# A change to a kernel

A Trainium2 kernel in raw Bass. Each change is traced through the code before it is run; then its result is given, and at the end why.

## The inputs

From the reference program:

~~~python
D_MODEL = 1024
BATCH = 1
SEQ = 256
DEPTH = 2
A_HEADS = 16
A_KV_HEADS = 4
A_HEAD_DIM = 64
A_REP = A_HEADS // A_KV_HEADS
IDX_HEADS = 8
IDX_DIM = 64
IDX_TOPK_MAX = 256
Q_BLOCK = 128
A_Q = A_HEADS * A_HEAD_DIM
A_KV = A_KV_HEADS * A_HEAD_DIM
A_IN = A_Q + 2 * A_KV + IDX_HEADS * IDX_DIM + IDX_DIM + IDX_HEADS
A_SPLITS = (A_Q, A_Q + A_KV, A_Q + 2 * A_KV, A_Q + 2 * A_KV + IDX_HEADS * IDX_DIM,
            A_Q + 2 * A_KV + IDX_HEADS * IDX_DIM + IDX_DIM)
B_HEADS = 4
B_DK = D_MODEL // 2 // B_HEADS
B_DV = D_MODEL // B_HEADS
B_GATE_RANK = 16
B_GATE_TAU = 16.0
B_CHUNK = 64
B_QK = B_HEADS * B_DK
B_V = B_HEADS * B_DV
B_IN = 2 * B_QK + 2 * B_V + B_GATE_RANK
B_SPLITS = (B_QK, 2 * B_QK, 2 * B_QK + B_V, 2 * B_QK + 2 * B_V)
D_FF = 4 * D_MODEL
ROPE_THETA = 500000.0
ROT_DIM = A_HEAD_DIM // 4
LN_EPS = 1e-5
RMS_EPS = 1e-6
DN_ALPHA = (2 * DEPTH) ** 0.25
DN_BETA = (8 * DEPTH) ** -0.25
N_A_LAYERS = (DEPTH + 1) // 2
N_B_LAYERS = DEPTH // 2
DEPTH_2 = 1
def setup_inputs(seed=0):
    out = dict(first_inputs(seed))
    for name, value in second_inputs(seed + 1).items():
        if name != "x":
            out[name + "_2"] = value
    return out
def setup_inputs(seed=0):
    import zlib
    import numpy as np
    out = dict(_drawn_inputs(seed))
    spreads = {}
    factors = {'b_b_a': 4.426,
     'b_g_norm': 8.0,
     'b_fgt_2': 32.856,
     'lam_q1_2': 4.431,
     'lam_k1_2': 3.186,
     'lam_k2_2': 2.822,
     'diff_norm_2': 2.768,
     'b_glu_2': 7.302,
     'conv_dw_b_2': 3.971,
     'conv_ln_g_2': 2.797,
     'conv_ln_b_2': 8.0,
     'b_gate_2': 8.0,
     'ffn_dw_b_2': 3.892}
    for name, (base, spread) in spreads.items():
        noise = np.random.default_rng([zlib.crc32(name.encode()), seed]).standard_normal(out[name].shape)
        drawn = base * np.exp(spread * noise) if base else spread * noise
        out[name] = __import__('jax').numpy.asarray(drawn.astype(out[name].dtype))
    for name, factor in factors.items():
        out[name] = (out[name] * factor).astype(out[name].dtype)
    return out
~~~

## The kernel

This version passes the check below. Parts that the changes do not touch are left out, as marked.

~~~python
import numpy as np
import concourse.bass as bass
from concourse import mybir
from concourse.alu_op_type import AluOpType as ALU
from contextlib import ExitStack
P = 128
S = 256
D = 1024
DB = D // P
RING = 4
UT = 16
UW = UT * P
# ... lines 13 to 45 left out
def plan():
    job, last, n = {}, {}, [0]
    def add(name, i=0, unit=None, banks=1):
        job[name, i] = n[0]
        n[0] += banks
        if unit:
            last[U0[unit] + i] = n[0] - 1
    def units(name, count, banks=1):
        for i in range(count):
            add(name, i, name, banks)
    def norm(name, mean=False):
        if mean:
            add(name + "_mean")
        add(name + "_sq"); add(name + "_rstd")
    units("iq", 2); add("ik"); add("iw"); add("rope", 0); add("rope", 1); add("rope", 2)
    units("k", 1); units("v", 1); add("rope", 3)
    for i in range(6):
        add("idx", i)
# ... lines 64 to 69 stand in the diff
            units(f"up{layer}{half}", 8); units(f"dn{layer}{half}", 8)
        norm(f"ln{2 * layer + 1}", True)
        if layer == 0:
            units("gq", 2); units("gk", 2); add("alow"); add("gate_a", 0); add("gate_a", 1)
            units("gv", 4)
            for l in range(7):
# ... lines 76 to 102 left out
JOB, LAST = plan()
# ... lines 104 to 141 left out
def build(nc, units_d, x_d, mem_d, pos_d, vec_d, const_d, narrow_a_d, narrow_b_d, narrow_f_d, w_a2_d, b_fgt_d, lam_d, out_d):
# ... lines 143 to 146 left out
    with ctx:
        def sem(name):
            return ctx.enter_context(nc.semaphore(name))
        def sbuf(name, shape, dt=f32, where=ctx):
            return where.enter_context(nc.sbuf_tensor(name, shape, dt))
# ... lines 152 to 169 left out
        ident, ones = const("ident"), const("ones", 0, P)
        lg = [sbuf(f"lg{i}", [P, 2, S]) for i in range(2)]
        pr = [sbuf(f"pr{i}", [P, 2, S]) for i in range(2)]
        pT = [sbuf(f"pT{i}", [P, 4, P]) for i in range(2)]
        nmax = sbuf("nmax", [P, 2, 2])
        rsum = sbuf("rsum", [P, 2, 2])
        rinv = sbuf("rinv", [P, 2])
        squares_of = pr + lg
        def stage(*tensors):
# ... lines 179 to 189 stand in the diff
            ("sqr0", [P, 2, S]), ("sqr1", [P, 2, S]))
        relu, sqr = [relu0, relu1], [sqr0, sqr1]
        narrow_b, w_a2, alow, gqT, gkT, gv_tok, rgate, gtmp, bcum, decay, qk, attnT, state1, state2 = stage(
            ("narrow_b", [P, DB, 16]), ("w_a2", [16, 512]), ("alow", [16, S]), ("gqT", [P, 4, S]), ("gkT", [P, 4, S]),
            ("gv_tok", [P, 2, D]), ("rgate", [P, 8, S]), ("gtmp", [P, 4, S]), ("bcum", [P, 4, S]), ("decay", [P, 4, S]),
            ("qk", [P, 8, S]), ("attnT", [P, 8, 64]), ("state1", [P, 4, S]), ("state2", [P, 4, S]))
        attnD = z[:, 4:8, :].rearrange("p a (b s) -> p (a b) s", s=P)
        state = [bcum, state1, state2]
        (narrow_f, aqT, gate, fqT, fkT, fv_tok, upad, conv, scpad, sgate, mtmp0, mtmp1, bhi, blo, lamv, lamt, fgt, fc,
         bfg) = stage(
            ("narrow_f", [P, DB, 8]), ("aqT", [P, 4, S]), ("gate", [P, 8, S]), ("fqT", [P, 4, S]), ("fkT", [P, 4, S]),
# ... lines 201 to 207 left out
        memT, xkT, xv_tok, xqT = stage(
            ("memT", [P, DB, S]), ("xkT", [P, 4, S]), ("xv_tok", [P, 2, 512]), ("xqT", [P, 4, S]))
        gh, gl, fpad0, fpad1, fconv, fth, fy = stage(
# ... lines 211 to 213 left out
        lin = [ctx.enter_context(nc.psum_tensor(f"lin{i}", [P, 2, S], f32)) for i in range(RING)]
        att = [ctx.enter_context(nc.psum_tensor(f"att{i}", [P, 512], f32)) for i in range(4)]
        raw_full = [sem(f"raw_full{i}") for i in range(RING)]
        hi_ready = sem("hi_ready")
        lo_ready = sem("lo_ready")
        job_done = sem("job_done")
        evac = [sem(f"evac{i}") for i in range(RING)]
        x_loaded, consts_loaded, vec_loaded = sem("x_loaded"), sem("consts_loaded"), sem("vec_loaded")
        pos_loaded, narrow_a_loaded, gla_loaded = sem("pos_loaded"), sem("narrow_a_loaded"), sem("gla_loaded")
        mix_loaded, mem_loaded, out_stored = sem("mix_loaded"), sem("mem_loaded"), sem("out_stored")
        split_hi, split_lo = sem("split_hi"), sem("split_lo")
        reduced, trig = sem("reduced"), sem("trig")
        roped, kswapped = sem("roped"), sem("kswapped")
# ... lines 227 to 232 stand in the diff
        softplus = sem("softplus")
        gr_tanh, lvl_arg, lvl_exp, lvl_qk, attn_acc = sem("gr_tanh"), sem("lvl_arg"), sem("lvl_exp"), sem("lvl_qk"), sem("attn_acc")
        state_psum, state_ready = sem("state_psum"), sem("state_ready")
        kd_ready, q_decayed, gla_squared, gla_y = sem("kd_ready"), sem("q_decayed"), sem("gla_squared"), sem("gla_y")
        fg_soft, fc_ready = sem("fg_soft"), sem("fc_ready")
        lam_dot, lam_exp = sem("lam_dot"), sem("lam_exp")
        ya_squared, b_y, b_hi, b_lo = sem("ya_squared"), sem("b_y"), sem("b_hi"), sem("b_lo")
        mixed, conv_done, conv_normed, conv_tanh = sem("mixed"), sem("conv_done"), sem("conv_normed"), sem("conv_tanh")
        ff_conv, ff_tanh, ff_y, ff_hi, ff_lo = sem("ff_conv"), sem("ff_tanh"), sem("ff_y"), sem("ff_hi"), sem("ff_lo")
        dve_step, act_step = sem("dve_step"), sem("act_step")
# ... lines 243 to 248 left out
        SPLIT = counts([(e, 4) for e in ("x", "ao", "mlp0", "gla", "go", "mlp1", "mix", "out", "mem", "xq")] + [("xo", 2), ("ffn", 4)])
# ... lines 250 to 264 left out
        def evacuated(eng, j, g=None):
            eng.wait_ge(evac[j % RING], per(j // RING + 1, g, 1))
        def filled(eng, j, g=None):
            eng.wait_ge(job_done, per(j + 1, g, RING))
        class Chain:
            def __init__(self, eng, s):
                self.eng, self.sem, self.n, self.g, self.step = eng, s, 0, None, 0
            def link(self, ins):
                ins.then_inc(self.sem, 1)
                self.n += 1
                self.eng.wait_ge(self.sem, per(self.n, self.g, self.step))
            def enter(self, g, step):
                self.g, self.step, self.first = g, step, self.n
# ... lines 278 to 286 stand in the diff
        def att_blocks(u):
# ... lines 288 to 300 stand in the diff
        def free_after(u, kinds):
            return u - 1 if u and UNITS_ATT[u][0] in kinds and UNITS_ATT[u - 1][0] in kinds else u
        block = ctx.enter_context(nc.Block())
        @block.sync
        def _(sp):
            def load(u):
# ... lines 307 to 320 left out
        def _(pe):
            mm = nc.tensor.matmul
            def bank(j, g=None):
                if j >= RING:
                    evacuated(pe, j - RING, g)
                return lin[j % RING]
# ... lines 327 to 334 left out
            def unit_up(u, j, g=None):
# ... lines 336 to 340 left out
                last.then_inc(job_done, 1)
            def unit_first(u, j, event, g=None):
# ... lines 343 to 349 left out
                last.then_inc(job_done, 1)
            def unit_down(u, j, first, g=None):
# ... lines 352 to 357 left out
                last.then_inc(job_done, 1)
            def unit_tok(u, j):
                arrived(u)
                o = bank(j)
                for t in range(2):
                    for k in range(DB):
                        at = slice(t * P, (t + 1) * P)
                        last = three(o[:, t, :], (xh[:, k, at], xl[:, k, at]), tile(u, 2 * k, 2), k == 0, k == DB - 1)
                last.then_inc(job_done, 1)
            def unit_wide(u, j, a):
                arrived(u)
                for b in range(2):
# ... lines 370 to 373 left out
                    last.then_inc(job_done, 1)
# ... lines 375 to 391 left out
            def square_sum(name, blocks=DB):
                o = bank(JOB[name + "_sq", 0])
                for c in range(blocks // 2):
                    added = c in PAIRS.get(name, ())
                    if added:
                        pe.wait_ge(paired, PAIRED[name] + PAIRS[name].index(c) + 1)
# ... lines 398 to 401 left out
                last.then_inc(job_done, 1)
            def spread(name, i=0, heads=1):
                pe.wait_ge(inv_ready, INV[name] + 1)
                o = bank(JOB[name + "_rstd", i])
                for n in range(heads):
                    for t in range(2):
                        col = 2 * (i * heads + n) + t
                        last = mm(o[:, n, t * P:(t + 1) * P], inv[:, col:col + 1].broadcast_to([P, P]), ident, start=True, stop=True)
                last.then_inc(job_done, 1)
# ... lines 411 to 414 left out
                spread(name)
                keep_warm(11)
            def layer_norm(name):
                keep_warm(5)
                pe.wait_ge(z_summed, SUMMED[name] + DB)
                mm(bank(JOB[name + "_mean", 0])[:, 0, :], ones, zsum[:], start=True, stop=True).then_inc(job_done, 1)
# ... lines 421 to 438 stand in the diff
                        mm(o, fqT[r, i // 2, q], fkT[r, i // 2, 0:w], start=True, stop=False)
                        last = mm(o, ident[0:8, i:i + 1].broadcast_to([8, P]), fc[:, 0:w], start=False, stop=True)
                    else:
                        last = mm(o, xqT[:, i, q], xkT[:, i, :], start=True, stop=True)
                last.then_inc(lg_ready, 1)
            def att_transpose(u):
                pe.wait_ge(p_ready, u + 1)
                if u:
                    pe.wait_ge(pT_sb, u)
                for n, (m, b) in enumerate(att_blocks(u)):
                    last = nc.tensor.transpose(att[2][:, n * P:(n + 1) * P], pr[u % 2][:, m, b * P:(b + 1) * P], ident)
                last.then_inc(pT_psum, 1)
# ... lines 451 to 463 stand in the diff
                    last = mm(o, v, pT[u % 2][:, n, :], start=b == 0, stop=b == att_keys(u, m) // P - 1)
                last.then_inc(pv_psum, 1)
            def att_step(s, u0, n):
                if s < n:
                    att_logits(u0 + s)
                if 2 <= s < n + 2:
# ... lines 470 to 475 stand in the diff
            o = bank(JOB["ik", 0])
            for k in range(DB):
                last = mm(o[:, 0, :], narrow_a[:, k, 0:P], h[:, k, :], start=k == 0, stop=k == DB - 1)
            last.then_inc(job_done, 1)
            o = bank(JOB["iw", 0])
            for t in range(2):
                for k in range(DB):
                    last = mm(o[:, t, 0:8], h[:, k, t * P:(t + 1) * P], narrow_a[:, k, P:P + 8], start=k == 0, stop=k == DB - 1)
            last.then_inc(job_done, 1)
            def rope(r, raw_jobs, src):
                for j in raw_jobs:
                    evacuated(pe, j)
                o = bank(JOB["rope", r])
                n = src.shape[1]
                mm(o[:, 0:n, :], const("perm"), src, start=True, stop=True).then_inc(job_done, 1)
            rope(0, [JOB["iq", 0]], iqT[:, 0:2, :])
            rope(1, [JOB["iq", 1]], iqT[:, 2:4, :])
            rope(2, [JOB["ik", 0]], ikT[:])
            ups("k")
            unit_tok(U0["v"], JOB["v", 0])
            rope(3, [JOB["k", 0]], kT[:])
            pe.wait_ge(roped, 3)
            for i in range(6):
                o = bank(JOB["idx", i])
                t, heads = (0, range(i, 8, 2)) if i < 2 else (1, [(0, 2), (4, 6), (1, 3), (5, 7)][i - 2])
                w = P * (t + 1)
                for n, hd in enumerate(heads):
                    r = slice(64 * (hd % 2), 64 * (hd % 2) + 64)
                    last = mm(o[:].rearrange("p a s -> p (a s)")[:, n * w:(n + 1) * w], iqT[r, hd // 2, t * P:(t + 1) * P], ikT[r, 0, 0:w], start=True, stop=True)
                last.then_inc(job_done, 1)
            ups("q")
            for i in range(4):
# ... lines 508 to 515 stand in the diff
            def mlp(layer):
                for half in range(2):
                    up, dn = f"up{layer}{half}", f"dn{layer}{half}"
                    with pe.Fori(0, 2) as g:
                        for i in range(RING):
                            if half == i == 0:
# ... lines 522 to 533 left out
            o = bank(JOB["alow", 0])
            for k in range(DB):
                last = mm(o[0:16, 0, :], narrow_b[:, k, :], h[:, k, :], start=k == 0, stop=k == DB - 1)
            last.then_inc(job_done, 1)
            evacuated(pe, JOB["alow", 0])
            for i in range(2):
# ... lines 540 to 543 left out
                last.then_inc(job_done, 1)
            for i in range(4):
                unit_tok(U0["gv"] + i, JOB["gv", i])
            def level(l):
# ... lines 548 to 550 left out
                for hd in range(4):
                    for c in range(4):
                        at = slice(c * 64, c * 64 + 64)
                        both = qk[:, 4 * (l % 2) + hd, at]
                        keys, queries = (both, both) if l < 6 else (gkT[:, hd, at], gqT[:, hd, at])
                        last = mm(o[64 * (c % 2):64 * (c % 2) + 64, hd * 2 + c // 2, :], keys, queries, start=True, stop=True)
                last.then_inc(job_done, 1)
# ... lines 558 to 564 left out
            for t in range(2):
# ... lines 566 to 568 left out
                last.then_inc(job_done, 1)
# ... lines 570 to 577 left out
            for c in range(3):
                t, r = c // 2, slice(64 * (c % 2), 64 * (c % 2) + 64)
                for i in range(2):
# ... lines 581 to 584 left out
                    last.then_inc(state_psum if c else job_done, 1)
            for t in range(2):
                for i in range(2):
# ... lines 588 to 592 left out
                    for n in range(2):
                        hd = 2 * i + n
                        for dv in range(2):
                            at = slice(hd * S + dv * P, hd * S + dv * P + P)
# ... lines 597 to 600 left out
                    last.then_inc(job_done, 1)
# ... lines 602 to 607 left out
            last.then_inc(job_done, 1)
# ... lines 609 to 621 left out
            last.then_inc(job_done, 1)
# ... lines 623 to 640 left out
            for i in range(1, 4):
                unit_up(U0["gate0"] + i, JOB["gate0", i])
                att_step(10 + i, ATT0["D"], 16)
                if i == 1:
# ... lines 645 to 648 left out
                    last.then_inc(job_done, 1)
# ... lines 650 to 664 left out
            for i in range(4):
                unit_up(U0["gate1"] + i, JOB["gate1", i])
                if i == 1:
# ... lines 668 to 671 left out
                    last.then_inc(job_done, 1)
# ... lines 673 to 712 left out
            banks = [bank(JOB["xo", 0] + b) for b in range(2)]
            for c in range(2):
                have("xo", c + 1)
                for b in range(2):
# ... lines 717 to 719 left out
                    if c:
                        last.then_inc(job_done, 1)
# ... lines 722 to 729 left out
            for n in range(DB * FB):
# ... lines 731 to 738 left out
                if k == FB - 1:
                    last.then_inc(job_done, 1)
            norm("post_ffn", 0)
        @block.scalar
        def _(act):
# ... lines 744 to 746 left out
            def two(t, c):
                return t[:, 2 * c:2 * c + 2, :]
            def high_part(u, g=None, used=None):
# ... lines 750 to 752 left out
                if u >= RING:
                    act.wait_ge(job_done, per(LAST[u - RING] + 1 if used is None else used, g, RING))
                f(whi[u % RING][:], raw[u % RING][:], ACT.Copy).then_inc(hi_ready, 1)
# ... lines 756 to 761 left out
            def copy(name, i, dst, scale=1.0):
                unit(name, i)
                j = JOB[name, i]
                f(dst, lin[j % RING][:], ACT.Copy, scale=scale).then_inc(evac[j % RING], 1)
            def split(event, src, ready, n=4):
                for c in range(n):
                    ready(c)
                    f(two(xh, c), two(src, c), ACT.Copy).then_inc(split_hi, 1)
# ... lines 770 to 778 left out
            def deviation(name, over, eps, n=2):
# ... lines 780 to 785 left out
                f(dev[:, 0:n], sums, ACT.Sqrt, scale=1.0 / over, bias=eps).then_inc(evac[j % RING], 1)
# ... lines 787 to 801 left out
            def att_exp(u):
                act.wait_ge(neg_ready, u + 1)
                if u >= 2:
                    act.wait_ge(pT_psum, u - 1)
                for m in range(2):
                    w = att_keys(u, m)
                    last = f(pr[u % 2][:, m, 0:w], lg[u % 2][:, m, 0:w], ACT.Exp, scale=-1.0, bias=nmax[:, u % 2, m:m + 1],
                             accum_out=rsum[:, u % 2, m:m + 1])
                last.then_inc(exp_done, 1)
            def att_transposed(u):
# ... lines 812 to 815 left out
                f(pT[u % 2][:, 0:n, :], att[2][:, 0:n * P].rearrange("p (n q) -> p n q", q=P), ACT.Copy).then_inc(pT_sb, 1)
            def att_result(u):
                act.wait_ge(pv_psum, u + 1)
                n = 1 if UNITS_ATT[u][0] == "D" else 2
                f(att_out(u), att[3][att_rows(u), 0:n * P], ACT.Copy).then_inc(o_done, 1)
            def att_step(s, u0, n):
                if 2 <= s < n + 2:
                    att_transposed(u0 + s - 2)
                if s < n:
                    att_exp(u0 + s)
                if 3 <= s < n + 3:
                    att_result(u0 + s - 3)
# ... lines 828 to 832 left out
            split("x", h, lambda c: act.wait_ge(x_loaded, 16))
# ... lines 834 to 843 left out
            filled(act, j)
            f(ikT[:, 0, :], lin[j % RING][:, 0, :], ACT.Copy).then_inc(evac[j % RING], 1)
            copy("k", 0, kT[:])
            copy("v", 0, v_tok[:])
            for i in range(6):
                j = JOB["idx", i]
                filled(act, j)
                if i >= 2:
                    act.wait_ge(idx_acc, i - 1)
# ... lines 853 to 861 stand in the diff
                for half in range(2):
                    up, dn = f"up{layer}{half}", f"dn{layer}{half}"
                    base = 8 * (2 * layer + half)
                    with act.Fori(0, 2) as g:
                        for i in range(RING):
                            j = JOB[up, i]
                            high_part(U0[up] + i + AHEAD, g, j)
                            filled(act, j, g)
                            f(relu[i % 2][:], lin[j % RING][:], ACT.Relu).then_inc(evac[j % RING], 1)
                            act.wait_ge(sqr_done, per(base + i + 1, g, RING))
                            f(fh[:, bass.ds(g * 8 + 2 * i, 2), :], sqr[i % 2][:], ACT.Copy).then_inc(fhi, 1)
# ... lines 873 to 885 left out
            f(alow[:], lin[j % RING][0:16, 0, :], ACT.Copy).then_inc(evac[j % RING], 1)
# ... lines 887 to 890 left out
            f(decay[:], decay[:], ACT.Ln, bias=one).then_inc(softplus, 1)
            def gla_fill(name, i):
                unit(name, i)
                f(two(rgate, i), lin[JOB[name, i] % RING][:], ACT.Tanh, scale=0.5).then_inc(gr_tanh, 1)
            def level_decay(l):
                act.wait_ge(lvl_arg, l + 1)
                f(decay[:], gtmp[:], ACT.Exp, scale=1.0 / 16).then_inc(lvl_exp, 1)
# ... lines 898 to 907 left out
            f(decay[:], bcum[:], ACT.Exp, scale=1.0 / 16).then_inc(lvl_exp, 1)
            f(gtmp[:], gtmp[:], ACT.Exp, scale=-1.0 / 16).then_inc(lvl_exp, 1)
# ... lines 910 to 912 left out
            for t in range(2):
                j = JOB["kd", t]
                filled(act, j)
                f(kd_tok[:, t, :], lin[j % RING][:].rearrange("p a s -> p (a s)"), ACT.Copy).then_inc(evac[j % RING], 1)
            for t in range(2):
                for i in range(2):
                    j = JOB["gla_o", 2 * t + i]
                    filled(act, j)
                    f(qk[:, 4 * i:4 * i + 4, t * P:(t + 1) * P], lin[j % RING][:].rearrange("p a (b s) -> p (a b) s", s=P), ACT.Copy).then_inc(evac[j % RING], 1)
# ... lines 922 to 929 left out
            split("go", qk, lambda c: evacuated(act, JOB["gla_rstd", c // 2]) if c % 2 else act.wait_ge(gla_y, c // 2 + 1))
# ... lines 931 to 944 left out
            f(fc[:], fc[:], ACT.Ln, bias=one[0:8, :]).then_inc(fg_soft, 1)
            act.wait_ge(lam_dot, 2)
            f(lamt[:, 2:4], lamt[:, 0:2], ACT.Exp).then_inc(lam_exp, 1)
# ... lines 948 to 956 left out
            def branch_split(n, src, ready):
                for c in range(2):
                    ready(c)
                    f(two(bhi, c), two(src, c), ACT.Copy).then_inc(b_hi, 1)
# ... lines 961 to 967 left out
            for s in range(10):
                if s < 4:
                    unit("c", s)
                    j = JOB["c", s]
                    if s % 2 == 0:
                        if s:
                            evacuated(act, JOB["c", s - 1])
                        for m in range(2):
                            last = f(mtmp[0][:, m, :], lin[j % RING][:, m, :], ACT.Tanh, scale=0.5, bias=hvec[:, 36 + s + m:37 + s + m])
                        last.then_inc(evac[j % RING], 1)
                else:
# ... lines 979 to 981 left out
                    if i % 3 == 0:
                        if i:
                            evacuated(act, JOB["s", i - 2])
                        f(mtmp[1][:], lin[j % RING][:], ACT.Copy).then_inc(evac[j % RING], 1)
                    elif i % 3 == 2:
                        f(two(sgate, i // 3), lin[j % RING][:], ACT.Copy).then_inc(evac[j % RING], 1)
                att_step(s, ATT0["D"], 16)
            att_step(10, ATT0["D"], 16)
            gates(0, 0)
            act.wait_ge(o_done, 24)
            for i in range(2):
                f(two(z, i), two(aqT, i), ACT.Square).then_inc(ya_squared, 1)
            for i in range(1, 4):
                if i == 3:
                    branch_split(0, aqT, lambda c: evacuated(act, JOB["ya_rstd", c]))
                gates(0, i)
                att_step(10 + i, ATT0["D"], 16)
                if i == 1:
                    deviation("ya", P, eps_rms, 8)
            for i in range(2):
                high_part(U0["br0"] + i + AHEAD)
                att_step(14 + i, ATT0["D"], 16)
            for i in range(4):
# ... lines 1005 to 1007 left out
                if i == 0:
                    branch_split(1, sgate, lambda c: act.wait_ge(b_y, c + 1))
                att_step(16 + i, ATT0["D"], 16)
            passed("br3")
            for i in range(4):
                if i < 2:
                    act.wait_ge(mixed, 4 + 2 * i + 2)
                gates(1, i)
                if i == 0:
                    branch_split(2, fqT, lambda c: act.wait_ge(o_done, 32))
                elif i == 1:
                    squares("conv", conv, is_centered("conv", 2), 2)
                elif i == 2:
                    deviation("conv", 512, eps_rms)
            for i in range(2):
                act.wait_ge(conv_normed, i + 1)
                if i == 0:
                    act.wait_ge(mixed, 8)
                f(mtmp[i][:], two(conv, i), ACT.Tanh, scale=0.5).then_inc(conv_tanh, 1)
            passed("br1")
            for i in range(4):
# ... lines 1029 to 1031 left out
                if i == 0:
                    branch_split(3, conv, lambda c: act.wait_ge(b_y, 2 + c + 1))
            passed("br2")
            split("out", z, lambda c: act.wait_ge(mixed, 12 + c + 1))
            act.dma_start(memT[:], mem_d).then_inc(mem_loaded, 16)
            for i in range(4):
                if i == 2:
                    deviation("mem", D, eps_rms)
# ... lines 1040 to 1057 left out
            split("xo", xqT, lambda c: act.wait_ge(o_done, ATT0["X"] + 2 * c + 2), 2)
            passed("xo")
            for c in range(4):
                j = JOB["xo", 0] + c
                filled(act, j)
                f(two(z, c), lin[j % RING][:], ACT.Copy).then_inc(evac[j % RING], 1)
# ... lines 1064 to 1069 left out
            for s in range(FB + 2):
                if s < FB:
# ... lines 1072 to 1076 left out
                    f(fpad[u % 2][:, :, 2:], lin[j % RING][:], ACT.Copy).then_inc(evac[j % RING], 1)
                if 1 <= s < FB + 1:
# ... lines 1079 to 1082 left out
                    f(fth[:, u % 2, :], fconv[:, u % 2, 0, :], ACT.Tanh, scale=0.5).then_inc(ff_tanh, 1)
                if s >= 2:
                    u = s - 2
                    act.wait_ge(ff_y, u + 1)
                    f(gh[:, u, :], fy[:, u % 2, :], ACT.Copy).then_inc(ff_hi, 1)
# ... lines 1088 to 1092 left out
        def _(dve):
# ... lines 1094 to 1096 left out
            def two(t, c):
                return t[:, 2 * c:2 * c + 2, :]
# ... lines 1099 to 1103 left out
            def read_out(ins, j):
                ins.then_inc(evac[j % RING], 1)
# ... lines 1106 to 1115 left out
            def inverse(name, n=2):
# ... lines 1117 to 1121 left out
                v.reciprocal(inv[:, 0:n], dev[:, 0:n]).then_inc(inv_ready, 1)
            def center(name, t, width, n=4):
                j = JOB[name + "_mean", 0]
                p = psum(j)
                for c in range(n):
                    ins = v.scalar_tensor_tensor(out=two(t, c), in0=over(p[:, 0, :]), scalar=-1.0 / width, in1=two(t, c), op0=ALU.mult, op1=ALU.add)
# ... lines 1128 to 1134 left out
            def scale(name, c, src, dst, g_name, i=0):
                j = JOB[name + "_rstd", 0]
                p = psum(j)
                for m in (2 * c, 2 * c + 1):
                    ins = v.scalar_tensor_tensor(out=dst[:, m, :], in0=src[:, m, :], scalar=vcol(g_name, i + m), in1=p[:, 0, :], op0=ALU.mult, op1=ALU.mult)
# ... lines 1140 to 1143 left out
            def layer_norm(name, layer, event, g_name, b_name):
                def bias(m):
                    return vcol(b_name, DB * layer + m)
                def low_biased(c):
                    dve.wait_ge(split_hi, SPLIT[event] + c + 1)
                    for m in (2 * c, 2 * c + 1):
                        ins = v.scalar_tensor_tensor(out=xl[:, m, :], in0=z[:, m, :], scalar=bias(m), in1=xh[:, m, :].bitcast(f32), op0=ALU.add, op1=ALU.subtract)
# ... lines 1151 to 1175 left out
            def rms_residual(name, g_name):
# ... lines 1177 to 1179 left out
                for c in range(4):
                    for m in (2 * c, 2 * c + 1):
                        ins = v.scalar_tensor_tensor(out=z[:, m, :], in0=z[:, m, :], scalar=vcol(g_name, m), in1=p[:, 0, :], op0=ALU.mult, op1=ALU.mult)
# ... lines 1183 to 1192 left out
            def residual(name, norm):
                for i in range(4):
                    low_part(U0[name] + i + AHEAD)
                    j = JOB[name, i]
                    read_out(v.scalar_tensor_tensor(out=two(z, i), in0=two(h, i), scalar=ALPHA, in1=psum(j)[:], op0=ALU.mult, op1=ALU.add), j)
                    evacuated(dve, j)
                    for m in (2 * i, 2 * i + 1):
                        add_up(m, SUMMED[norm] + m + 1)
            def att_neg(u):
                k, i, t = UNITS_ATT[u]
                dve.wait_ge(lg_ready, u + 1)
                if u >= 2:
# ... lines 1205 to 1213 stand in the diff
                    last = v.tensor_tensor_reduce(out=lg[u % 2][:, m, 0:w], in0=att_scores(u, m), in1=mask, scale=-(128 if k == "X" else 64) ** -0.5,
                                                  scalar=3.0e38, op0=ALU.add, op1=ALU.min, accum_out=nmax[:, u % 2, m:m + 1])
                last.then_inc(neg_ready, 1)
            def att_scale(u):
                dve.wait_ge(exp_done, u + 1)
                if u:
                    dve.wait_ge(p_ready, u)
                link(v.reciprocal(rinv[:], rsum[:, u % 2, :]))
                p0, p1 = [pr[u % 2][:, m, 0:att_keys(u, m)] for m in range(2)]
                if UNITS_ATT[u][0] == "D":
# ... lines 1224 to 1230 left out
            def att_step(s, u0, n):
                if s < n:
                    att_neg(u0 + s)
                if 1 <= s < n + 1:
                    att_scale(u0 + s - 1)
# ... lines 1236 to 1261 left out
            def rope(r, dst):
                j = JOB["rope", r]
                n = dst.shape[1]
                p = psum(j)
                read_out(v.tensor_tensor(rtmp[:, 0:n, :], p[:, 0:n, :], over(sinT, n), ALU.mult), j)
                link(v.tensor_tensor(dst, dst, over(cosT, n), ALU.mult))
                evacuated(dve, j)
                v.tensor_tensor(dst, dst, rtmp[:, 0:n, :], ALU.add).then_inc(roped, 1)
                dve.wait_ge(roped, r + 1)
# ... lines 1271 to 1278 left out
            v.tensor_copy(kswap[0:64, :, :], kT[64:128, :, :]).then_inc(kswapped, 1)
            v.tensor_copy(kswap[64:128, :, :], kT[0:64, :, :]).then_inc(kswapped, 1)
            for i in range(6):
# ... lines 1282 to 1284 left out
                for n, hd in enumerate(heads):
                    first = i in (0, 2) and n == 0
                    ins = v.scalar_tensor_tensor(out=work[:, t, 0:w], in0=rbuf[i % 2][:, n * w:(n + 1) * w], scalar=iw[:, t, hd:hd + 1],
# ... lines 1288 to 1293 left out
            for t in range(2):
                w = P * (t + 1)
                for _ in range(TOPK // 8):
                    link(v.max(top8[:], work[:, t, 0:w]))
                    link(v.match_replace(work[:, t, 0:w], top8[:], work[:, t, 0:w], TAKEN))
                link(v.tensor_scalar(selbias[:, t, 0:w], work[:, t, 0:w], TAKEN, NEG, ALU.not_equal, ALU.mult))
# ... lines 1300 to 1311 stand in the diff
            layer_norm("ln0", 0, "mlp0", "ln_mix_g", "ln_mix_b")
            def mlp(layer):
                for half in range(2):
                    up, dn = f"up{layer}{half}", f"dn{layer}{half}"
                    base = 8 * (2 * layer + half)
                    with dve.Fori(0, 2) as g:
                        for i in range(RING):
# ... lines 1319 to 1322 left out
                            at = bass.ds(g * 8 + 2 * i, 2)
                            v.tensor_tensor(fl[:, at, :], sqr[i % 2][:], fh[:, at, :].bitcast(f32), ALU.subtract).then_inc(flo, 1)
                    with dve.Fori(0, 2) as g:
                        for i in range(RING):
# ... lines 1327 to 1330 left out
                            if half == 0:
                                ins = v.scalar_tensor_tensor(out=z[:, m, :], in0=h[:, m, :], scalar=ALPHA, in1=p[:, 0:1, :], op0=ALU.mult, op1=ALU.add)
                            else:
                                ins = v.tensor_tensor(z[:, m, :], z[:, m, :], p[:, 0:1, :], ALU.add)
# ... lines 1335 to 1367 left out
            def level_pairs(l):
# ... lines 1369 to 1372 left out
                for side, src in ((0, gkT), (1, gqT)):
                    part = [t.rearrange("p a (n two w) -> p (a n) two w", two=2, w=half)[:, :, side, :] for t in (qk[:, 4 * (l % 2):4 * (l % 2) + 4, :], src[:], decay[:])]
                    ins = v.tensor_tensor(part[0], part[1], part[2], ALU.mult)
                ins.then_inc(lvl_qk, 1)
            def level_sum(l):
                j = JOB["level", l]
                p = psum(j)[:].rearrange("p a (b s) -> p (a b) s", s=64)
                mask = const("level", 64 * l, 64 * l + 64)[:, None, :].broadcast_to([P, 8, 64])
# ... lines 1381 to 1430 left out
            for c in (1, 2):
                for i in range(2):
# ... lines 1433 to 1435 left out
                    for n in range(2):
                        hd = 2 * i + n
                        ins = v.scalar_tensor_tensor(out=state[c][:, hd, :], in0=state[c - 1][:, hd, :], scalar=decay[:, hd, c * 64 + 63:c * 64 + 64],
                                                     in1=att[2 * c - 2 + i][:, n * S:(n + 1) * S], op0=ALU.mult, op1=ALU.add)
                    ins.then_inc(state_ready, 1)
            def gated(hd):
                evacuated(dve, JOB["gla_o", hd // 2])
                evacuated(dve, JOB["gla_o", 2 + hd // 2])
                for dv in range(2):
                    m = 2 * hd + dv
                    ins = v.scalar_tensor_tensor(out=rgate[:, m, :], in0=rgate[:, m, :], scalar=vcol("b_g_norm", dv), in1=qk[:, m, :], op0=ALU.mult, op1=ALU.mult)
# ... lines 1447 to 1455 left out
            for hd in range(4):
                j = JOB["gla_rstd", hd // 2]
                p = psum(j)
                if hd % 2:
                    ins = v.scalar_tensor_tensor(out=two(qk, hd), in0=two(rgate, hd), scalar=0.5, in1=over(p[:, 1, :]), op0=ALU.mult, op1=ALU.mult)
                    read_out(ins, j)
                else:
                    ins = v.scalar_tensor_tensor(out=two(qk, hd), in0=two(rgate, hd), scalar=0.5, in1=over(p[:, 0, :]), op0=ALU.mult, op1=ALU.mult)
# ... lines 1464 to 1472 left out
            for i in range(2):
                v.tensor_tensor_reduce(out=pr[0][:, i, 0:64], in0=lamv[:, 2 * i, :], in1=lamv[:, 2 * i + 1, :], scale=1.0, scalar=0.0,
                                       op0=ALU.mult, op1=ALU.add, accum_out=lamt[:, i:i + 1]).then_inc(lam_dot, 1)
# ... lines 1476 to 1483 left out
            link(v.tensor_tensor_scan(out=fc[:], data0=const("ones")[0:8, :], data1=fgt[:], initial=0.0, op0=ALU.mult, op1=ALU.add))
# ... lines 1485 to 1490 left out
            def conv_taps(n0, n1):
                for n in range(n0, min(n1, 4 * CONV_K)):
# ... lines 1493 to 1496 left out
                    else:
                        ins = v.scalar_tensor_tensor(out=conv[:, b, :], in0=x, scalar=w, in1=conv[:, b, :], op0=ALU.mult, op1=ALU.add)
# ... lines 1499 to 1516 left out
            def branch_sum(n, b, i, event=None):
                for c in (2 * i, 2 * i + 1):
# ... lines 1519 to 1524 left out
                    else:
                        ins = v.scalar_tensor_tensor(out=two(z, c), in0=t[:], scalar=0.5, in1=two(z, c), op0=ALU.mult, op1=ALU.add)
# ... lines 1527 to 1531 left out
            for s in range(10):
                next_low(*(("c", s) if s < 4 else ("s", s - 4)))
                if s < 4 and s % 2:
# ... lines 1535 to 1538 left out
                    for m in range(2):
                        b = s - 1 + m
                        ins = v.scalar_tensor_tensor(out=upad[:, b, CPAD:], in0=p[:, m, :], scalar=vcol("b_glu_2", b), in1=mtmp[0][:, m, :], op0=ALU.add, op1=ALU.mult)
# ... lines 1542 to 1557 left out
            for i in range(1, 4):
# ... lines 1559 to 1562 left out
                elif i == 3:
                    for c in range(2):
                        j = JOB["ya_rstd", c]
                        p = psum(j)
                        for n in range(2):
                            hd = 2 * c + n
                            ins = v.scalar_tensor_tensor(out=aqT[:, hd, :], in0=aqT[:, hd, :], scalar=hvec[:, 40:41], in1=p[:, n, :], op0=ALU.mult, op1=ALU.mult)
# ... lines 1570 to 1598 left out
            for b in range(4):
                ins = v.scalar_tensor_tensor(out=conv[:, b, :], in0=conv[:, b, :], scalar=vcol("conv_ln_g_2", b), in1=p[:, 0, :], op0=ALU.mult, op1=ALU.mult)
# ... lines 1601 to 1652 left out
            for s in range(FB + 2):
                if s < FB:
# ... lines 1655 to 1657 left out
                    for m in range(2):
# ... lines 1659 to 1661 left out
                        ins = v.scalar_tensor_tensor(out=acc, in0=x[:, 2:2 + S], scalar=vcol("ffn_dw_2", 4 * FB + b), in1=acc, op0=ALU.mult, op1=ALU.add)
# ... lines 1663 to 1757 left out
~~~

## The check

Each version is built for the chip and then run in the instruction-level simulator with its race detector on. The run must end, and the outputs must be finite and agree with the reference within bounds. A version can fail by a data race, a semaphore race, a deadlock, NaN or inf, wrong values, a read of memory that it has not written, or a refusal by the build. The simulator fills memory that was never written with NaN and refuses most reads of bytes that still belong to an earlier tile.

## Change 1, to the kernel above

~~~diff
--- before.py
+++ after.py
@@ -64,6 +64,8 @@
     units("q", 4)
     for i in range(4):
         add("rope", 4 + i)
+    for p in range(8):
+        add("scores", p, banks=2)
     units("ao", 4); norm("ln0", True)
     for layer in range(2):
         for half in range(2):
@@ -179,11 +181,13 @@
             with ExitStack() as own:
                 return [sbuf(t[0], t[1], t[2] if len(t) > 2 else f32, own) for t in tensors]
         (narrow_a, qT, kT, kswap, v_tok, iqT, ikT, cosT, sinT, ang, turns, posi, iw, work, selbias, rbuf0, rbuf1, rtmp,
-         top8) = stage(
+         top8, pT2, pT3, amax, asum) = stage(
             ("narrow_a", [P, DB, 136]), ("qT", [P, 8, S]), ("kT", [P, 2, S]), ("kswap", [P, 2, S]),
             ("v_tok", [P, 2, S]), ("iqT", [P, 4, S]), ("ikT", [P, 1, S]), ("cosT", [P, S]), ("sinT", [P, S]),
             ("ang", [P, S]), ("turns", [P, S]), ("posi", [P, S], i32), ("iw", [P, 2, 8]), ("work", [P, 2, S]),
-            ("selbias", [P, 2, S]), ("rbuf0", [P, 512]), ("rbuf1", [P, 512]), ("rtmp", [P, 2, S]), ("top8", [P, 8]))
+            ("selbias", [P, 2, S]), ("rbuf0", [P, 512]), ("rbuf1", [P, 512]), ("rtmp", [P, 2, S]), ("top8", [P, 8]),
+            ("pT2", [P, 4, P]), ("pT3", [P, 4, P]), ("amax", [P, 4, 2]), ("asum", [P, S]))
+        scores, apT = lg + pr, pT + [pT2, pT3]
         rbuf = [rbuf0, rbuf1]
         fh, fl, relu0, relu1, sqr0, sqr1 = stage(
             ("fh", [P, 16, S], f32r), ("fl", [P, 16, S], f32r), ("relu0", [P, 2, S]), ("relu1", [P, 2, S]),
@@ -227,6 +231,7 @@
         idx_acc = sem("idx_acc")
         lg_ready, neg_ready, exp_done, p_ready = sem("lg_ready"), sem("neg_ready"), sem("exp_done"), sem("p_ready")
         pT_psum, pT_sb, pv_psum, o_done = sem("pT_psum"), sem("pT_sb"), sem("pv_psum"), sem("o_done")
+        a_exp, a_pT_psum, a_pT_sb, a_pv_psum, a_done = sem("a_exp"), sem("a_pT_psum"), sem("a_pT_sb"), sem("a_pv_psum"), sem("a_done")
         z_summed, centered, squared, normed = sem("z_summed"), sem("centered"), sem("squared"), sem("normed")
         paired, scaled, inv_ready = sem("paired"), sem("scaled"), sem("inv_ready")
         sqr_done, fhi, flo = sem("sqr_done"), sem("fhi"), sem("flo")
@@ -278,9 +283,9 @@
             def leave(self, times):
                 assert self.n - self.first == self.step, (self.n - self.first, self.step)
                 self.n, self.g = self.first + times * self.step, None
-        UNITS_ATT = [("A", i, None) for i in range(16)] + [("D", j, t) for j in range(4) for t in range(2)] \
+        UNITS_ATT = [("D", j, t) for j in range(4) for t in range(2)] \
             + [("F", i, None) for i in range(8)] + [("X", j, None) for j in range(4)]
-        ATT0 = {k: [u[0] for u in UNITS_ATT].index(k) for k in "ADFX"}
+        ATT0 = {k: [u[0] for u in UNITS_ATT].index(k) for k in "DFX"}
         def att_keys(u, m):
             k, i, t = UNITS_ATT[u]
             return {"X": S, "D": P * ((t or 0) + 1)}.get(k, P * (m + 1))
@@ -288,13 +293,13 @@
             return [(m, b) for m in range(1 if UNITS_ATT[u][0] == "D" else 2) for b in range(att_keys(u, m) // P)]
         def att_rows(u):
             k, i, t = UNITS_ATT[u]
-            return slice(64 * (i % 2), 64 * (i % 2) + 64) if k in "AF" else slice(0, P)
+            return slice(64 * (i % 2), 64 * (i % 2) + 64) if k == "F" else slice(0, P)
         def att_cols(u):
             k, i, t = UNITS_ATT[u]
             return slice(P * t, P * t + P) if k == "D" else slice(0, S)
         def att_out(u):
             k, i, t = UNITS_ATT[u]
-            return {"A": qT, "D": aqT, "F": fqT, "X": xqT}[k][att_rows(u), i // 2 if k in "AF" else i, att_cols(u)]
+            return {"D": aqT, "F": fqT, "X": xqT}[k][att_rows(u), i // 2 if k == "F" else i, att_cols(u)]
         def att_scores(u, m):
             bank, at = (m, 0) if UNITS_ATT[u][0] == "D" else (u % 2, S * m)
             return att[bank][:, at:at + att_keys(u, m)]
@@ -421,18 +426,14 @@
                 norm(name)
             def att_logits(u):
                 k, i, t = UNITS_ATT[u]
-                if free_after(u, "AFX"):
-                    pe.wait_ge(neg_ready, free_after(u, "AFX"))
+                if free_after(u, "FX"):
+                    pe.wait_ge(neg_ready, free_after(u, "FX"))
                 for m in range(2):
                     o = att_scores(u, m)
                     w = att_keys(u, m)
                     q = slice((m if t is None else t) * P, (m if t is None else t) * P + P)
                     r = att_rows(u)
-                    if k == "A":
-                        pe.wait_ge(roped, 5 + i // 4)
-                        keys = kT if i // 4 % 2 == i % 2 else kswap
-                        last = mm(o, qT[r, i // 2, q], keys[r, i // 8, 0:w], start=True, stop=True)
-                    elif k == "D":
+                    if k == "D":
                         r = slice(64 * m, 64 * m + 64)
                         last = mm(o, aqT[r, i, q], akT[r, i, 0:w], start=True, stop=True)
                     elif k == "F":
@@ -451,13 +452,11 @@
             def att_values(u):
                 k, i, t = UNITS_ATT[u]
                 pe.wait_ge(pT_sb, u + 1)
-                if free_after(u, "AF"):
-                    pe.wait_ge(o_done, free_after(u, "AF"))
+                if free_after(u, "F"):
+                    pe.wait_ge(o_done, free_after(u, "F"))
                 for n, (m, b) in enumerate(att_blocks(u)):
                     o = att[3][att_rows(u), m * P:(m + 1) * P]
-                    if k == "A":
-                        v = v_tok[:, b, 64 * (i // 4):64 * (i // 4) + 64]
-                    elif k == "F":
+                    if k == "F":
                         v = fv_tok[:, b, 64 * i:64 * i + 64]
                     else:
                         v = (av_tok if k == "D" else xv_tok)[:, b, i * P:(i + 1) * P]
@@ -470,6 +469,38 @@
                     att_transpose(u0 + s - 2)
                 if 3 <= s < n + 3:
                     att_values(u0 + s - 3)
+            def pair_scores(p):
+                pe.wait_ge(roped, 5 + p // 2)
+                j = JOB["scores", p]
+                o = [bank(j + e) for e in range(2)]
+                for m in range(2):
+                    w, q = P * (m + 1), slice(m * P, m * P + P)
+                    for e in range(2):
+                        r = slice(64 * e, 64 * e + 64)
+                        keys = kT if p // 2 % 2 == e else kswap
+                        last = mm(o[e][:, m, 0:w], qT[r, p, q], keys[r, p // 4, 0:w], start=True, stop=True)
+                        if m:
+                            last.then_inc(job_done, 1)
+            def pair_transposes(p):
+                for e in range(2):
+                    pe.wait_ge(a_exp, 2 * p + e + 1)
+                    if p:
+                        pe.wait_ge(a_pT_sb, 2 * (p - 1) + e + 1)
+                    for n, (m, b) in enumerate(((0, 0), (1, 0), (1, 1))):
+                        last = nc.tensor.transpose(att[e][:, n * P:(n + 1) * P], scores[2 * (p % 2) + e][:, m, b * P:(b + 1) * P], ident)
+                    last.then_inc(a_pT_psum, 1)
+            def pair_values(p):
+                pe.wait_ge(a_pT_sb, 2 * p + 2)
+                if p >= 2:
+                    pe.wait_ge(a_done, p - 1)
+                o = att[2 + p % 2]
+                for b in range(2):
+                    q0, n = b * P, 2 - b
+                    for at, w in ((0, v_tok[:, b, 64 * (p // 2):64 * (p // 2) + 64]), (S, ones[:, 0:64])):
+                        for e in range(2):
+                            t = apT[2 * (p % 2) + e][:, 2 * b:2 * b + n, :]
+                            last = mm(o[64 * e:64 * e + 64, at + q0:at + S], w, t, start=b == at == 0, stop=b == 1 and at == S)
+                last.then_inc(a_pv_psum, 1)
             ups("iq", "x")
             pe.wait_ge(consts_loaded, 16)
             pe.wait_ge(narrow_a_loaded, 16)
@@ -508,8 +539,14 @@
                 rope(4 + i, [JOB["q", i]], qT[:, 2 * i:2 * i + 2, :])
             pe.wait_ge(kswapped, 2)
             evacuated(pe, JOB["v", 0])
-            for s in range(16 + 3):
-                att_step(s, ATT0["A"], 16)
+            for s in range(8 + 2):
+                if s < 8:
+                    pair_scores(s)
+                if 2 <= s:
+                    pair_values(s - 2)
+                if 1 <= s < 9:
+                    pair_transposes(s - 1)
+            pe.wait_ge(a_pT_sb, 16)
             keep_warm(9)
             ups("ao", "ao")
             layer_norm("ln0")
@@ -853,9 +890,27 @@
                 f(rbuf[i % 2][:], lin[j % RING][:].rearrange("p a s -> p (a s)"), ACT.Relu, scale=64 ** -0.5).then_inc(evac[j % RING], 1)
             for i in range(4):
                 copy("q", i, two(qT, i))
-            for s in range(16 + 3):
-                att_step(s, ATT0["A"], 16)
-            split("ao", qT, lambda c: act.wait_ge(o_done, 4 * c + 4))
+            def pair_exp(p):
+                j = JOB["scores", p]
+                for e in range(2):
+                    evacuated(act, j + e)
+                    sc = scores[2 * (p % 2) + e]
+                    for m in range(2):
+                        w = P * (m + 1)
+                        last = f(sc[:, m, 0:w], sc[:, m, 0:w], ACT.Exp, scale=-1.0, bias=amax[:, 2 * (p % 2) + e, m:m + 1])
+                    last.then_inc(a_exp, 1)
+            def pair_transposed(p):
+                for e in range(2):
+                    act.wait_ge(a_pT_psum, 2 * p + e + 1)
+                    if p >= 2 and e == 0:
+                        act.wait_ge(a_pv_psum, p - 1)
+                    f(apT[2 * (p % 2) + e][:, 0:3, :], att[e][:, 0:3 * P].rearrange("p (n q) -> p n q", q=P), ACT.Copy).then_inc(a_pT_sb, 1)
+            for s in range(8 + 1):
+                if s < 8:
+                    pair_exp(s)
+                if s:
+                    pair_transposed(s - 1)
+            split("ao", qT, lambda c: act.wait_ge(a_done, 2 * c + 2))
             passed("ao")
             layer_norm("ln0", "mlp0", lambda m: vcol("ln_mix_b", m))
             def mlp(layer):
@@ -1205,9 +1260,7 @@
                     dve.wait_ge(exp_done, u - 1)
                 for m in range(2):
                     w = att_keys(u, m)
-                    if k == "A":
-                        mask = selbias[:, m, 0:w]
-                    elif k == "X":
+                    if k == "X":
                         mask = const("zero").broadcast_to([P, S])
                     else:
                         mask = const("chunk" if k == "D" else "causal", P * (1 - (m if t is None else t)), S)
@@ -1300,12 +1353,31 @@
                 link(v.tensor_tensor(selbias[:, t, 0:w], selbias[:, t, 0:w], const("causal", P * (1 - t), S), ALU.add))
                 next_low("q", t + 1)
             rope(4, two(qT, 0))
-            for s in range(16 + 1):
-                att_step(s, ATT0["A"], 16)
+            def pair_neg(p):
+                j = JOB["scores", p]
+                for e in range(2):
+                    filled(dve, j + e)
+                    if p >= 2:
+                        dve.wait_ge(a_pT_psum, 2 * (p - 2) + e + 1)
+                    for m in range(2):
+                        w = P * (m + 1)
+                        last = v.tensor_tensor_reduce(out=scores[2 * (p % 2) + e][:, m, 0:w], in0=lin[(j + e) % RING][:, m, 0:w], in1=selbias[:, m, 0:w],
+                                                      scale=-64 ** -0.5, scalar=3.0e38, op0=ALU.add, op1=ALU.min, accum_out=amax[:, 2 * (p % 2) + e, m:m + 1])
+                    read_out(last, j + e)
+            def pair_result(p):
+                dve.wait_ge(a_pv_psum, p + 1)
+                o = att[2 + p % 2]
+                link(v.reciprocal(asum[:], o[:, S:2 * S]))
+                v.tensor_tensor(qT[:, p, :], o[:, 0:S], asum[:], ALU.mult).then_inc(a_done, 1)
+            for s in range(8 + 2):
+                if s < 8:
+                    pair_neg(s)
                 if s < 3:
                     rope(5 + s, two(qT, 1 + s))
                 if s == 3:
                     next_low("q", 3)
+                if s >= 2:
+                    pair_result(s - 2)
             for c in range(4):
                 low("ao", qT, c)
             residual("ao", "ln0")
~~~

### Trace

1. The diff, hunk by hunk.
- `plan()`: eight `scores` jobs of two banks each are added after `rope` 4..7 and before `ao`.
- Stage: `pT2`, `pT3`, `amax`, `asum` are added, plus the lists `scores = lg + pr` and `apT`.
- Semaphores: `a_exp`, `a_pT_psum`, `a_pT_sb`, `a_pv_psum`, `a_done`.
- `UNITS_ATT` loses its 16 A units. `ATT0`, `att_rows`, `att_out` and the `free_after` kinds follow.
- PE: the A branches leave `att_logits` and `att_values`. `pair_scores`, `pair_transposes`, `pair_values` and a loop of 10 trips are added, with a final wait `a_pT_sb` 16.
- ACT: `pair_exp` and `pair_transposed` are added; the `ao` split waits on `a_done`.
- DVE: the A mask branch goes. `pair_neg` and `pair_result` are added, with `rope(5 + s)` inside the new loop.

2. Job numbers. `add("rope", 4 + i)` gives four consecutive jobs, R, R+1, R+2, R+3 for ropes 4..7. The new `add("scores", p, banks=2)` then gives `scores` 0 the jobs R+4 and R+5. With `RING = 4`, these use the `lin` banks of R (rope 4) and R+1 (rope 5). `scores` 1 takes those of ropes 6 and 7. In all 16 jobs are added, a multiple of 4, so later bank parities stay put.

3. PE, first trip. `pair_scores(0)` waits `roped` 5, met by the DVE's `rope(4)` with `r + 1 = 5`. Then `o = [bank(j + e) for e in range(2)]` calls `bank(R+4)` and `bank(R+5)` before any matmul. `bank` runs `evacuated(pe, j - RING, g)`, so PE waits for evac of R and of R+1, that is, of rope 4 and rope 5. Who evacuates rope 5?

4. The DVE's `rope(r, dst)` does so: `read_out(v.tensor_tensor(rtmp[...], p[...], over(sinT, n), ALU.mult), j)`. For r = 4 this stands before the loop, so evac of R arrives. For r = 5 the call is `rope(5 + s, two(qT, 1 + s))` at s = 0, printed after `pair_neg(0)`.

5. DVE, first trip. `pair_neg(0)` begins with `filled(dve, j + e)` for e = 0: `job_done >= R+5`. That count needs PE's first `last.then_inc(job_done, 1)` in `pair_scores(0)`, which sits after both `bank` calls. PE waits for evac of rope 5; the DVE reaches that evac only after the fill. The two wait on each other.

6. Can anything else satisfy either wait? `evac[(R+1) % 4]` is a cumulative count, `(R+1)//4 + 1`, and each job on that bank gives one increment. The earlier occupants account for only `(R+1)//4`. ACT at this point sits in `pair_exp(0)`, in `evacuated(act, j)`, which needs `read_out(last, j)` of `pair_neg(0)`. No engine has an increment to offer. PE issues ropes 4..7 before its pair loop, so job_done has reached only R+4, one short. The old code had no such tie, because its A scores went to `att[0]` and `att[1]`, not to `lin`.

7. Could the 508-515 lines alter this? They print as `rope(4 + i, [JOB["q", i]], ...)`, and a PE rope waits for the raw q evac, not for a rope evac. The DVE side has `rope(4, two(qT, 0))` directly before the new functions. The cycle lies wholly in printed lines.

8. The remaining hand-offs in the A phase. `scores[2*(p%2)+e]` is rewritten for p = 2 after `a_pT_psum >= e + 1`, and PE transposed only after `a_exp`, so `amax` is free too. `att[e]` for p = 1 waits `a_pT_sb >= e + 1`; for p = 7, 13 + e. `apT` for p = 2 waits `a_pv_psum` 1. `att[2 + p % 2]` for p = 2 waits `a_done` 1. These slots close.

9. Accumulation in `pair_values`. `start=b == at == 0` is true for b = 0, at = 0 in each half of 64 partitions, which clears the bits of the bank in its two quadrants. The Trainium skill's page on PSUM says a later matmul without the flag overwrites where the bit is clear and adds where it is set. So at = 256, b = 0 overwrites 256 columns, and b = 1 adds on columns 128..255 and 384..511. The values look right: blocks 0:2 are key block 0 for both query tiles, block 2 is (1,1). The ones matmul gives row sums on all 64 rows, so `asum` matches `o[:, 0:S]`. `asum` and the product each have one PSUM input, which is legal on VectorE.

10. Renumbering of `o_done`. ACT still holds `act.wait_ge(o_done, 24)` after `att_step(10, ATT0["D"], 16)`, and no hunk touches it. Previously A gave 16 and D gave 8, making 24. Now `att_result` for D gives 8, and ACT itself is the incrementer, so the count stands at 8 with a final possible total of 8 + 8 + 4 = 20. ACT would stop there for ever. `branch_split(2, ...)` with `o_done` 32 is stale in the same way. This is a second, independent hang.

11. Weighing. The first fault met is the cycle at `pair_scores(0)`: PE waits on the rope 5 evac, while the DVE waits on `job_done` R+5 ahead of `rope(5)`. It holds on every schedule. Even without it, the wait for 24 on a semaphore that stands at 8 stops ACT. No earlier race or illegal operand was found in printed lines. The forecast is a deadlock.

Verdict before the run: it deadlocks (chance of passing: 2 in 100).

### Result

The version deadlocked.

~~~text
DeadlockException: Deadlock detected!
simulate(): machine quiescent with 43 timeline(s) still parked — deadlock:
  core 0 I-10857: parked on SemWait { wait: SyncWait { sync_type: semaphore, id: 106, ant_name: Some("job_done"), wait_mode: sem_ge_imm, wait_value: Some(25), wait_reg: None }, receive_overhead_ns: 7 }
  core 0 I-13658: parked on SemWait { wait: SyncWait { sync_type: semaphore, id: 96, ant_name: Some("barrier_Pool_Activation_PE_DVE_SP_gather"), wait_mode: sem_ge_imm, wait_value: Some(4), wait_reg: None }, receive_overhead_ns: 8 }
  core 0 I-78: parked on SemWait { wait: SyncWait { sync_type: semaphore, id: 105, ant_name: Some("lo_ready"), wait_mode: sem_ge_imm, wait_value: Some(11), wait_reg: None }, receive_overhead_ns: 0 }
  core 0 I-8899: parked on SemWait { wait: SyncWait { sync_type: semaphore, id: 107, ant_name: Some("evac0"), wait_mode: sem_ge_imm, wait_value: Some(7), wait_reg: None }, receive_overhead_ns: 8 }
[cut]
~~~

## Trying a fix

Steps 3 to 5 found it. Rope 5 is job 21 and `scores` 0 starts at job 24, so `job_done` 25 is the first `filled` of `pair_neg(0)`, and `evac0` 7 is `pair_exp(0)` behind it. PE's own wait is cut. Step 10 names stale `o_done` counts.

~~~diff
--- before.py
+++ after.py
@@ -1044,5 +1044,5 @@
             att_step(10, ATT0["D"], 16)
             gates(0, 0)
-            act.wait_ge(o_done, 24)
+            act.wait_ge(o_done, ATT0["F"])
             for i in range(2):
                 f(two(z, i), two(aqT, i), ACT.Square).then_inc(ya_squared, 1)
@@ -1070,5 +1070,5 @@
                 gates(1, i)
                 if i == 0:
-                    branch_split(2, fqT, lambda c: act.wait_ge(o_done, 32))
+                    branch_split(2, fqT, lambda c: act.wait_ge(o_done, ATT0["X"]))
                 elif i == 1:
                     squares("conv", conv, is_centered("conv", 2), 2)
@@ -1353,5 +1353,6 @@
                 link(v.tensor_tensor(selbias[:, t, 0:w], selbias[:, t, 0:w], const("causal", P * (1 - t), S), ALU.add))
                 next_low("q", t + 1)
-            rope(4, two(qT, 0))
+            for i in range(4):
+                rope(4 + i, two(qT, i))
             def pair_neg(p):
                 j = JOB["scores", p]
@@ -1373,6 +1374,4 @@
                 if s < 8:
                     pair_neg(s)
-                if s < 3:
-                    rope(5 + s, two(qT, 1 + s))
                 if s == 3:
                     next_low("q", 3)
~~~

The DVE now empties jobs 20 to 23 before it waits for any `scores` fill, so both `bank` calls pass for pairs 0 and 1, and later pairs need only earlier `pair_neg` calls. `ATT0["F"]` is 8 and `ATT0["X"]` is 16, the totals after the D and F units. No memory is added. The remaining risk is an old unit count in a left-out line, or a race that the deadlock hid. Chance of passing: 84 in 100.

The patched version failed with a data race.

~~~text
RaceCondition: Single-core race (core 0)
WRITE(asum) without proper synchronization with prior op READ(asum) which is DVE instruction #140, but this WRITE is only synchronized with DVE instructions through #139.
Prior Instruction I-10900 : DVE TensorTensor wait:S[dve_step]>=74 out=[dt.float32@qT_set:[[2048, 128], [1, 256]]] in=[dt.float32@att2_set:[[512, 128], [1, 256]], dt.float32@asum_set:[[256, 128], [1, 256]]] op=AluOpType.mult  update:S[a_done]++1
Current Instruction I-10912 : DVE Reciprocal wait:S[a_pv_psum]>=2 out=[dt.float32@asum_set:[[256, 128], [1, 256]]] in=[dt.float32@att3_set+256:[[512, 128], [1, 256]]]  update:S[dve_step]++1
~~~

### A second try, on top of the first

The deadlock of change 1 is gone, and a race that it hid now shows. The message sets a READ of `asum` by I-10900, the multiply of `pair_result(0)` from `att2_set`, against the WRITE by I-10912, the reciprocal of `pair_result(1)`, which reads `att3_set` after `a_pv_psum` 2. The `link` orders the reciprocal before its own multiply only. That multiply raises `a_done`, but the DVE never waits on it, and `a_pv_psum` 2 rests on work older than it: PE waits `a_done` 1 only in `pair_values(2)`. A repair can make each reciprocal wait for the multiply before it, `a_done` p, as `rope` does with `roped` for `rtmp`. The other new buffers, `scores`, `amax` and `apT`, are rewritten only after waits that come back through another engine.

~~~diff
--- before.py
+++ after.py
@@ -1367,4 +1367,6 @@
                     read_out(last, j + e)
             def pair_result(p):
+                if p:
+                    dve.wait_ge(a_done, p)
                 dve.wait_ge(a_pv_psum, p + 1)
                 o = att[2 + p % 2]
~~~

Before `pair_result(p)` the DVE has issued p multiplies, each adding 1 to `a_done`, so the new wait is always met by its own earlier work and cannot close a cycle. It orders the write of `asum` after every earlier read. The split and `low` of `ao` reach the last product through `a_done` 8. The D and F phases have not yet run in this version, so a race or an old count in a left-out line may remain. Chance of passing: 82 in 100.

The patched version passed the check.

The run confirms that the deadlock and the race on `asum` are gone; the patched version was not run on a chip. The patch cures both and keeps the change. Only rope 5 had to move ahead of `pair_neg(0)`: ropes 6 and 7 could stand between `pair_neg(0)` and `pair_neg(1)`, whose banks they free. The two `o_done` hunks passed with the rest, but neither was tested alone.

## Why change 1 failed

The rule comes from the code: no engine may wait for work that a partner can do only after an increment which that engine itself gives later. The interleaved ropes were safe while A logits did not claim `lin` banks. The same semaphore waits would hang a chip.

For this race on `asum`, the checker wants a wait or an explicit drain that covers the last reader before its bytes are rewritten, on one engine too. The old code guards `rinv` in the same form: `att_scale` waits `p_ready` u before its reciprocal, though the lines that raise `p_ready` are left out.

The trace in hindsight. The forecast was right. Steps 3 to 5 decided it, and step 6's "one short" is exact.

Step 10's second hang holds by count: `o_done` stands at 8, can total 20, and was asked for 24 and 32. It was not run by itself; the patched version uses `ATT0["F"]` = 8 and `ATT0["X"]` = 16.

The trace checked the slots of `scores`, `amax`, `att` and `apT`, but not the reuse of `asum`. The first try's run showed that the checker objects to it, and the patched version adds `dve.wait_ge(a_done, p)`.

To carry over. When work moves onto a shared ring of banks, number the jobs and check, for each bank claimed, that the consumer frees its previous job before waiting for the new one, or for any other job that the producer fills only after it has claimed that bank. When units leave a shared list, recount every literal wait on its semaphores. For each new single buffer, find the wait or explicit drain that covers its last reader before the next write, even when one engine does both.
